# A change to a kernel

A Trainium2 kernel in raw Bass. Each change is traced through the code before it is run; then its result is given, and at the end why.

## The inputs

From the reference program:

~~~python
D_MODEL = 1024
BATCH = 1
SEQ = 256
DEPTH = 2
D_MIX = 2 * D_MODEL
SSD_WIDTH = D_MIX // 2
SSD_HEAD_DIM = 64
SSD_HEADS = SSD_WIDTH // SSD_HEAD_DIM
SSD_GROUPS = 2
SSD_STATE = 64
SSD_CONV = 4
SSD_CHUNK = 128
D_XBC = SSD_WIDTH + 2 * SSD_GROUPS * SSD_STATE
D_SSD_IN = SSD_WIDTH + D_XBC + SSD_HEADS
MLSTM_WIDTH = D_MIX // 4
MLSTM_HEAD_DIM = 128
MLSTM_HEADS = MLSTM_WIDTH // MLSTM_HEAD_DIM
MLSTM_CONV = 4
MLSTM_CHUNK = 128
D_MLSTM_IN = 2 * MLSTM_WIDTH + 2 * MLSTM_HEADS
RWKV_WIDTH = D_MIX // 4
RWKV_HEAD_DIM = 64
RWKV_HEADS = RWKV_WIDTH // RWKV_HEAD_DIM
RWKV_DECAY_RANK = 64
RWKV_AAA_RANK = 64
RWKV_GATE_RANK = 128
D_RWKV_IN = 3 * RWKV_WIDTH + RWKV_DECAY_RANK + RWKV_AAA_RANK + RWKV_GATE_RANK
D_IN = D_SSD_IN + D_MLSTM_IN + D_RWKV_IN
D_FF = 2816
FFN_HALF = 0.5
EPS = 1e-6
RWKV_GN_EPS = 64e-5
_first_inputs = first_inputs
_narrow_inputs = first_inputs
DEPTH_2 = 1
ATTN_WIDTH = D_MODEL // 2
CONV_WIDTH = D_MODEL - ATTN_WIDTH
HEAD_DIM = 64
CONV_K = 3
def setup_inputs(seed=0):
    out = dict(first_inputs(seed))
    for name, value in second_inputs(seed + 1).items():
        if name != "x":
            out[name + "_2"] = value
    return out
def setup_inputs(seed=0):
    import zlib
    import numpy as np
    out = dict(_drawn_inputs(seed))
    spreads = {}
    factors = {}
    for name, (base, spread) in spreads.items():
        noise = np.random.default_rng([zlib.crc32(name.encode()), seed]).standard_normal(out[name].shape)
        drawn = base * np.exp(spread * noise) if base else spread * noise
        out[name] = jnp.asarray(drawn.astype(out[name].dtype))
    for name, factor in factors.items():
        out[name] = (out[name] * factor).astype(out[name].dtype)
    return out
~~~

## The kernel

This version passes the check below. Parts that the changes do not touch are left out, as marked.

~~~python
from contextlib import ExitStack
import numpy as np
import concourse.bass as bass
from concourse import mybir
F32 = mybir.dt.float32
I32 = mybir.dt.int32
F32R = mybir.dt.float32r
ALU = mybir.AluOpType
ACT = mybir.ActivationFunctionType
AX = mybir.AxisListType
T = 256
D = 1024
# ... lines 13 to 24 left out
def columns(spec):
    at, out = 0, {}
# ... lines 27 to 36 left out
LC, LN = columns(LAYER_SPEC)
# ... lines 38 to 46 left out
CC, CN = columns(CONST_SPEC)
def in_parts(name, what):
    return name != "w_ada_2" and not (name == "w_in" and what[1] >= EARLY)
def blocks():
# ... lines 51 to 62 left out
    out.extend(("w_in_2", 0, ("two", n)) for n in range(12))
    out.extend(("w_out_2", 0, ("two", n)) for n in range(4))
    ffn("w_up_2", "w_down_2", 0)
# ... lines 66 to 72 stand in the diff
        self.sem, self.n, self.at = sem, 0, {}
    def up(self, *event):
        self.n += 1
        if event:
            self.at[event] = self.n
        return self.sem, 1
    def on(self, *event):
        return self.sem, self.at[event] if Signal.known else 1
    def last(self):
        return self.sem, self.n
    def clear(self):
        self.n, self.at = 0, {}
class Blank:
    def wait_ge(self, sem, n):
        return self
    def then_inc(self, sem, n):
        return self
    def matmul(self, *a, **k):
        return self
    def transpose(self, *a, **k):
        return self
    def activation(self, *a, **k):
        return self
    def tensor_tensor(self, *a, **k):
        return self
    def tensor_scalar(self, *a, **k):
        return self
    def scalar_tensor_tensor(self, *a, **k):
        return self
# ... lines 102 to 109 left out
    def memset(self, *a, **k):
        return self
# ... lines 112 to 115 left out
        self.do, self.passed = engine, {}
    def wait_ge(self, sem, n):
        if n > self.passed.get(id(sem), 0):
            self.passed[id(sem)] = n
            self.do.wait_ge(sem, n)
def in_turns(steps, turns, needs):
# ... lines 122 to 131 stand in the diff
        assert len(out) > before, done
# ... lines 133 to 151 stand in the diff
            return done["rwkv"] == steps["rwkv"]
        if s == "fin" and k == 0:
# ... lines 154 to 163 stand in the diff
                return all(done[n] == steps[n] for n in [*lanes, "scan", "proj", "ssd"])
            if k == 4:
                return done["fin"] == steps["fin"]
        return True
    return in_turns(steps, turns, needs)
def second_order_of(steps):
    attends = [f"att{j}" for j in range(4)]
    turns = ["proj", "conv", *attends, "norm1", "norm0", "first"]
    def needs(s, k, done):
        if s == "conv":
            return done["proj"] >= 2 * (20 + k) + 2
        if s in attends:
            return done["proj"] >= 24
        if s == "norm1" and k == 0:
            return done["conv"] == steps["conv"]
        if s == "norm0" and k == 0:
            return all(done[n] == steps[n] for n in attends)
        if s == "first":
# ... lines 182 to 184 left out
def hybrid_kernel(nc, xin, wst, lp, sp2, cst, out):
    ctx = ExitStack()
    with ctx:
        def sb(name, shape, dt=F32):
# ... lines 189 to 198 left out
        p_pe, p_act, p_dve, p_pool = sig("p_pe"), sig("p_act"), sig("p_dve"), sig("p_pool")
        s_pe, s_act, s_dve, s_pool = sig("s_pe"), sig("s_act"), sig("s_dve"), sig("s_pool")
        r_pe, r_act, r_dve, r_pool = sig("r_pe"), sig("r_act"), sig("r_dve"), sig("r_pool")
        l_pe, l_act, l_dve = ([sig(f"l_{n}{j}") for j in range(4)] for n in ("pe", "act", "dve"))
        d_pe, d_act, d_dve, d_pool = sig("d_pe"), sig("d_act"), sig("d_dve"), sig("d_pool")
# ... lines 204 to 211 left out
        bank = [ctx.enter_context(nc.psum_tensor(f"bank{i}", [128, 512], F32)) for i in range(8)]
# ... lines 213 to 217 left out
        C = sb("C", [128, CC["gs"]])
# ... lines 219 to 221 left out
        TT2 = sb("TT2", [128, 3, T])
# ... lines 223 to 227 left out
        with ExitStack() as part_a:
# ... lines 229 to 236 left out
            MS = sa("MS", [128, 2192])
# ... lines 238 to 244 left out
            XC = sa("XC", [128, 12, T])
            RW = sa("RW", [128, 8 * T])
            Y = sa("Y", [128, 16, T])
        with ExitStack() as part_d:
# ... lines 249 to 252 left out
            XEr, BIGr, _, XMr, _, XCr = (sr(n, list(q.shape)) for n, q in (
# ... lines 254 to 275 left out
        ident = C[:, CC["id"]:CC["id"] + 128]
# ... lines 277 to 280 left out
        m0 = C[:, CC["m0"]:CC["m0"] + 128]
        def lpc(name, i=0, p=slice(0, 128)):
            return LP[p, LC[name] + i:LC[name] + i + 1]
# ... lines 284 to 291 left out
        turn = {i: q for q, i in enumerate(splits)}
# ... lines 293 to 338 left out
            return p_pool.on("ada", what[1] // 12, what[1] % 12 + 8) if name == "w_ada_2" else p_pe.on("tile", l, 2 * what[1] + 1)
# ... lines 340 to 365 left out
        def dve_rsqrt(e, signal, src, n, scale, bias, at, event, floor=False):
# ... lines 367 to 450 left out
        def pe_ffn(e, f):
            gu, dn, l = ffn_names(f)
            for j in range(NF):
# ... lines 454 to 463 left out
                for h in range(2):
                    for k in range(KT):
                        if j + h == 0:
                            e.wait_ge(*x_low_on(f, k))
                        at = k * 256 + h * 128
# ... lines 469 to 482 left out
            for n in range(KT):
# ... lines 484 to 487 left out
                for h in range(2):
                    q = turn_of(dn, l, ("rows", n, h))
                    e.wait_ge(*low_on(q))
                    for k in range(11):
# ... lines 492 to 494 left out
                        m = three(e, b[:, 0:T], q, slice(k * 128, k * 128 + 128), HH[:, kk, :], HL[:, kk, :], kk == 0, kk == NF - 1)
                    m.then_inc(*f_pe.up("dn", f, n, h))
        def act_hidden(e, f, j):
            e.wait_ge(*f_dve.on("h", f, j))
            e.do.activation(HH[:, j, :], HT[:, j % 3, :], ACT.Copy).then_inc(*f_act.up("hh", f, j))
        def act_ffn(e, f):
# ... lines 501 to 506 stand in the diff
                if f == 4:
                    if j >= 2:
                        e.wait_ge(*f_dve.on("conv", j - 2))
# ... lines 510 to 513 left out
                    e.do.activation(FP[:, 2 * (j % 2):2 * (j % 2) + 2, 2:T + 2], b[:, :].rearrange("p (a t) -> p a t", a=2),
                                    ACT.Copy).then_inc(*f_act.up())
                    if j >= 2:
                        e.wait_ge(*f_dve.on("h", f, j - 2))
                    e.do.activation(FA[:, j % 2, :], b[:, T:2 * T], ACT.Identity, scale=spc("fw", 110 + j), bias=spc("fb", 22 + j)).then_inc(*f_act.up())
                    if j >= 3:
                        e.wait_ge(*f_pool.on("hl", f, j - 3))
                    e.do.activation(HT[:, j % 3, :], b[:, 0:T], ACT.Identity, scale=spc("fw", 88 + j), bias=spc("fb", j)).then_inc(*f_act.up("taken", f, j))
# ... lines 522 to 571 left out
        def dve_conv(e, j):
            q = FP[:, 2 * (j % 2):2 * (j % 2) + 2, :]
            e.wait_ge(*f_act.on("taken", 4, j))
            for d, ch, a, event in ((FA[:, j % 2, :], 22 + j, 1, "conv_g"), (HT[:, j % 3, :], j, 0, "conv")):
                e.do.scalar_tensor_tensor(d, q[:, a, 0:T], spc("fw", ch), d, ALU.mult, ALU.add).then_inc(*f_dve.up())
                e.wait_ge(*f_dve.last())
                e.do.scalar_tensor_tensor(d, q[:, a, 1:T + 1], spc("fw", 44 + ch), d, ALU.mult, ALU.add).then_inc(*f_dve.up(event, j))
        def dve_ffn(e, f):
            gu, dn, l = ffn_names(f)
            if f == 4:
                e.wait_ge(*b_act.on("xnh2", 0))
                e.do.memset(FP[:, :, 0:2], 0.0).then_inc(*f_dve.up("pads"))
# ... lines 584 to 589 stand in the diff
                    continue
                if f < 4 and j == 1:
# ... lines 592 to 599 left out
            for n in range(KT):
                for h in range(2):
                    if h == 1:
# ... lines 603 to 609 left out
                        if f < 3:
                            e.wait_ge(*f_act.on("xnh", f, n))
                            e.do.scalar_tensor_tensor(XNL[:, n, :], X[:, n, :], lpc("n1" if f == 1 else "nm", n), XNH[:, n, :].bitcast(F32),
                                                   ALU.mult, ALU.subtract).then_inc(*f_dve.up("xnl", f, n))
# ... lines 614 to 651 left out
        p64 = slice(0, 64)
        rate, mst, scl, w0h, a0h, oka, mid, gf1, m2 = (KP[:, a:b] for a, b in (
            (0, 1), (1, 2), (2, 14), (14, 18), (18, 22), (22, 26), (26, 42), (42, 50), (50, 54)))
        def conved(ch):
            return XC[:, ch, :] if ch < 8 else BC[:, ch - 8, :] if ch < 10 else XC[:, ch - 2, :]
        def tile_bank(i):
            return bank[2 + i % 4] if i < 14 else bank[i % 2]
        def ada_at(i):
            return (i - 4) // 2 if i % 2 == 0 and i >= 20 else None
        def is_conv(i):
# ... lines 662 to 669 stand in the diff
            return i % 2 == 1 and i // 2 < EARLY - AHEAD
        def pe_proj(e, l):
            f = 2 * l
            for i in range(43):
                n, s, b = i // 2, i % 2, tile_bank(i)
                for half in range(2):
                    if i < 40 and half == 0:
                        if i < 4:
                            e.wait_ge(*f_dve.on("add", f, 2 + i))
                        elif i < 14:
                            e.wait_ge(*p_dve.on("first", l, i - 4))
                        elif i < 16:
                            e.wait_ge(*p_act.on("rstd", l))
                        else:
                            e.wait_ge(*p_act.on("first", l, i - 2))
                            if ada_at(i - 2) is not None:
                                e.wait_ge(*p_dve.on("ada", l, ada_at(i - 2)))
                        if n < EARLY:
                            e.wait_ge(*low_on(turn_of("w_in", l, ("two", n))))
                        else:
                            e.wait_ge(*landed(place["w_in", l, ("two", n)]))
                            e.wait_ge(*p_dve.on("normed", l, 4))
                    if i < 40:
                        for kt in range(4 * half, 4 * half + 4):
                            at = slice(kt * 256 + s * 128, kt * 256 + s * 128 + 128)
                            if n < EARLY:
                                if i == 0:
                                    e.wait_ge(*f_dve.on("xnl", f, kt))
                                m = three(e, b[:, 0:T], turn_of("w_in", l, ("two", n)), at, XNH[:, kt, :], XNL[:, kt, :], kt == 0, kt == KT - 1)
                            else:
                                wt = ring[:, place["w_in", l, ("two", n)] % NSLOT, :]
                                m = e.do.matmul(b[:, 0:T], wt[:, at], XN[:, kt, :], start=kt == 0, stop=kt == KT - 1)
                        if half:
                            m.then_inc(*p_pe.up("tile", l, i))
                    if half and i == 0:
                        e.wait_ge(*f_pool.on("sum", f, KT - 2))
# ... lines 706 to 712 stand in the diff
                    if half and ada_at(i) is not None:
                        n = ada_at(i)
                        if i >= 40:
                            e.wait_ge(*p_act.on("first", l, 38))
                            e.wait_ge(*p_dve.on("ada", l, n - 1))
                        e.wait_ge(*p_pool.on("ada", l, n))
                        for s in range(2):
                            m = e.do.matmul(bank[0][:, 256 + s:257 + s], AD[:, n % 2, 128 * s:128 * s + 128], ones[:, 0:1], start=True, stop=True)
                        m.then_inc(*p_pe.up("ada", l, n))
                    yield
        def act_proj(e, l):
            for i in range(43):
# ... lines 725 to 731 stand in the diff
                    e.wait_ge(*p_dve.on("second", l, i - 2))
                    e.do.activation(TT2[:, (i - 2) % 3, :], conved(channel(i - 2)), ACT.Tanh).then_inc(*p_act.up("third", l, i - 2))
                if is_conv(i) or is_gate(i):
                    e.wait_ge(*p_pe.on("tile", l, i))
                    if ada_at(i) is not None:
                        e.wait_ge(*p_pe.on("ada", l, ada_at(i)))
                if is_conv(i):
                    e.wait_ge(*p_dve.on("start", l))
                    if i >= 18:
# ... lines 741 to 749 stand in the diff
        def dve_first(e, l, i):
            e.wait_ge(*p_pe.on("tile", l, i))
            e.wait_ge(*p_act.on("rstd", l))
            e.do.tensor_tensor(UP[:, i % 3, 1:T + 1], tile_bank(i)[:, 0:T], ACC[:, :], ALU.mult).then_inc(*p_dve.up("first", l, i))
        def dve_second(e, l, i):
            if i < 14:
                o = us[:, i, :]
                e.wait_ge(*p_pool.on("sub", l, i))
                e.do.scalar_tensor_tensor(o, o, lpc("mu", i), UP[:, i % 3, 1:T + 1], ALU.mult, ALU.add).then_inc(*p_dve.up("second", l, i))
# ... lines 759 to 773 stand in the diff
                else:
                    e.do.tensor_scalar(Y[:, o, :], q, 0.5, 0.5, ALU.mult, ALU.add).then_inc(*p_dve.up("second", l, i))
        def dve_start(e, l):
            e.wait_ge(*landed_lp(l))
            e.do.memset(XM[:, :, 0:3], 0.0).then_inc(*p_dve.up())
            e.do.memset(UP[:, :, 0:1], 0.0).then_inc(*p_dve.up())
            for i in range(3):
                e.do.memset(RW[64:128, i * T:i * T + T], 0.0).then_inc(*p_dve.up())
            e.do.tensor_scalar(LP[:, LC["sw"]:LC["sn"]], LP[:, LC["sw"]:LC["sn"]], 0.5, None, ALU.mult).then_inc(*p_dve.up("start", l))
            e.wait_ge(*p_dve.last())
        def dve_proj(e, l):
            for i in range(43):
# ... lines 786 to 788 left out
                if i == 0:
                    e.wait_ge(*p_pe.on("sums", l))
                    dve_rsqrt(e, p_dve, bank[0][:, 0:2], 2, 1.0 / D, EPS, 0, ("rstd", l))
# ... lines 792 to 821 left out
        def pool_proj(e, l):
            for step in range(86):
# ... lines 824 to 836 left out
                    e.do.tensor_tensor(AD[:, n % 2, :], wt[:, 0:256], wt[:, 256:512], ALU.add).then_inc(*p_pool.up("ada", l, n))
                n = (step - 4) // 4
                if 8 <= n < 20:
                    at = place["w_ada_2", 0, ("two", 12 * l + n - 8)]
# ... lines 841 to 851 left out
        cum2, ex2, nmm2 = (RW[:, i * T:i * T + T] for i in range(3))
        up = UP[:, :, :].rearrange("p n t -> p (n t)")
# ... lines 854 to 859 left out
        def colv(c, i):
            return COL[:, c * 192 + i * 64:c * 192 + i * 64 + 64]
        def pe_scan(e, l):
# ... lines 863 to 865 left out
            for name, o in (("wdf", b[0:64, 0:T]), ("wig", b[0:64, T:2 * T])):
                for kt in range(KT):
                    at = LC[name] + kt * 64
# ... lines 869 to 992 left out
        def dve_scan(e, l):
# ... lines 994 to 1039 left out
            e.do.tensor_tensor(ex, nmm, cum, ALU.subtract).then_inc(*s_dve.up("rows", l))
            yield
            yield
            for h in range(4):
                yield
                yield
                e.wait_ge(*s_act.on("wi", l, h))
                for c in range(2):
                    e.do.scalar_tensor_tensor(wT[:, c, :], b[:, c * 128:c * 128 + 128], colv(c, 2)[:, 32 + h:33 + h], m0, ALU.add,
# ... lines 1049 to 1051 left out
                e.wait_ge(*s_act.on("ww", l, h))
# ... lines 1053 to 1061 left out
                e.wait_ge(*s_act.on("den", l, h))
                e.do.tensor_tensor(den, den, emt, ALU.max).then_inc(*s_dve.up())
                e.wait_ge(*s_dve.last())
                e.do.reciprocal(den, den).then_inc(*s_dve.up())
# ... lines 1066 to 1072 stand in the diff
            yield
            yield
            yield
# ... lines 1076 to 1078 left out
            for h in range(4):
                o = Y[:, 8 + h, :]
                e.wait_ge(*s_pe.on("rstd rows", l, h // 2))
                e.do.scalar_tensor_tensor(o, o, lpc("mn", h), b[:, h % 2 * T:h % 2 * T + T], ALU.mult, ALU.mult).then_inc(*s_dve.up("normed", l, h))
                if h % 2:
                    dve_y_low(e, s_act, s_dve, l, 8 + h)
# ... lines 1085 to 1091 left out
        def dve_y_low(e, high, signal, l, k):
            yh, yl = y_parts(k)
            e.wait_ge(*high.on("yh", l, k))
            e.do.tensor_tensor(yl, Y[:, k, :], yh.bitcast(F32), ALU.subtract).then_inc(*signal.up("yl", l, k))
# ... lines 1096 to 1117 left out
        def pe_rwkv(e, l):
# ... lines 1119 to 1129 left out
            for j in range(4):
                e.wait_ge(*r_act.on("lora", l, j))
                at = LC["gup"] + 128 * j
# ... lines 1133 to 1248 left out
        half = (slice(0, 64), slice(64, 128))
# ... lines 1250 to 1258 left out
        def key_rows(j, which, c):
            at = 128 * j + 64 * which
# ... lines 1261 to 1266 left out
        def pe_lane(e, l, j):
# ... lines 1268 to 1307 left out
            for c in range(4):
# ... lines 1309 to 1329 left out
                at = 256 + 64 * c
# ... lines 1331 to 1368 left out
        def dve_lane(e, l, j):
# ... lines 1370 to 1396 left out
            for c in range(4):
                at = 3 * j + min(c, 2)
# ... lines 1399 to 1449 left out
        def dve_fin(e, l):
# ... lines 1451 to 1459 left out
            e.do.tensor_copy(frx.rearrange("p (n d) -> p n d", d=64), rn.unsqueeze(2).to_broadcast([128, 16, 64])).then_inc(*r_dve.up("heads rx", l))
            yield
            for j in range(4):
                q, o = yv[:, j, :], Y[:, 12 + j, :]
# ... lines 1464 to 1470 left out
        def pool_fin(e, l):
            for _ in range(3):
# ... lines 1473 to 1476 left out
        cb = MS[:, 0:512].rearrange("p (n l) -> p n l", n=4)
        bt, dte, S0 = MS[:, 512:640], MS[:, 640:656], MS[:, 656:1168]
        m4s = [MS[:, 1168:1680], MS[:, 1680:2192]]
# ... lines 1480 to 1486 stand in the diff
            e.wait_ge(*f_dve.on("add", 2 * l, 7))
            for g in range(2):
                for c in range(2):
                    s, pg, o = c * 128, slice(64 * g, 64 * g + 64), (2 * c + g) * 128
                    if g > c:
                        e.wait_ge(*d_pe.last())
                    e.do.matmul(b[:, o:o + 128], Bf[pg, s:s + 128], Cf[pg, s:s + 128], start=True, stop=True).then_inc(*d_pe.up("cb", l))
            yield
            e.wait_ge(*d_act.on("cb", l))
            e.do.transpose(b[:, 0:128], Bf[:, 0:128], ident).then_inc(*d_pe.up("bt", l))
            yield
# ... lines 1498 to 1508 stand in the diff
                    yield
                if c == 0:
                    yield
                    e.wait_ge(*d_dve.on("xe", l))
                    for g in range(2):
# ... lines 1514 to 1550 stand in the diff
                    for i in range(4):
                        s = T * i + c * 128
# ... lines 1553 to 1569 stand in the diff
            for c in range(2):
                yield
                yield
# ... lines 1573 to 1601 stand in the diff
            yield
            e.wait_ge(*s_act.on("cols", l))
            e.wait_ge(*p_pe.on("tile", l, 13))
            e.do.tensor_tensor(dte, COL[:, 384:400], colv(0, 0)[:, 0:16], ALU.subtract).then_inc(*d_dve.up("dte", l))
            yield
            for c in range(2):
# ... lines 1608 to 1615 stand in the diff
                    yield
                if c == 0:
                    e.wait_ge(*d_act.on("dte", l))
                    e.wait_ge(*d_dve.last())
                    e.do.tensor_tensor(xe.rearrange("p (h d) -> p h d", h=16), xd.rearrange("p (h d) -> p h d", h=16),
                                       dte.unsqueeze(2).to_broadcast([128, 16, 64]), ALU.mult).then_inc(*d_dve.up("xe", l))
# ... lines 1622 to 1663 stand in the diff
            yield
            e.wait_ge(*d_pe.on("rstd rows", l))
            for k in range(8):
                e.do.scalar_tensor_tensor(Y[:, k, :], Y[:, k, :], lpc("sn", k), b[:, k // 4 * T:k // 4 * T + T], ALU.mult, ALU.mult).then_inc(
                    *d_dve.up("normed", l, k))
# ... lines 1669 to 1676 stand in the diff
            yield
        def out_turn(l, n):
            return turn_of("w_out", l, ("deep", n))
        def act_ahead(e, l):
            for n in range(3):
                if n == 0:
                    for j in range(4):
                        e.wait_ge(*l_pe[j].on("Y", l, 3))
                    e.wait_ge(*s_dve.on("normed", l, 3))
# ... lines 1686 to 1691 left out
        def dve_ahead(e, l):
            for n in range(3):
                if n == 0:
                    for j in range(4):
                        e.wait_ge(*l_pe[j].on("Y", l, 3))
# ... lines 1697 to 1703 left out
        def pe_out_part(e, l, n, i0, i1):
            q = out_turn(l, n)
            for i in range(i0, i1):
# ... lines 1707 to 1709 left out
                m = three(e, bank[n][:, 0:T], q, slice(k * 128, k * 128 + 128), yh, yl, i == 0, i == 15)
            if i1 == 16:
                m.then_inc(*o_pe.up(l, n))
        def pe_ahead(e, l):
            yield
# ... lines 1715 to 1721 stand in the diff
        def pe_out(e, l):
            for n in range(KT):
                if n >= 2:
                    e.wait_ge(*low_on(out_turn(l, n)))
                    e.wait_ge(*(r_dve.on("y", l, n - 2) if n < 6 else s_dve.on("normed", l, 3) if n == 6 else d_dve.on("normed", l, 7)))
                pe_out_part(e, l, n, 12 if n < 2 else 0, 16)
        def act_out(e, l):
            for n in range(KT):
# ... lines 1730 to 1733 left out
                e.do.activation(XNH[:, n, :], X[:, n, :], ACT.Copy, scale=lpc("n2", n)).then_inc(*o_act.up("xnh", l, n))
                act_high(e, out_turn(l, n) + AHEAD)
        def dve_out(e, l):
            for n in range(KT):
                e.wait_ge(*o_pe.on(l, n))
                e.do.tensor_tensor(X[:, n, :], bank[n][:, 0:T], X[:, n, :], ALU.add).then_inc(*o_dve.up("add", l, n))
                e.wait_ge(*o_act.on("xnh", l, n))
                e.do.scalar_tensor_tensor(XNL[:, n, :], X[:, n, :], lpc("n2", n), XNH[:, n, :].bitcast(F32), ALU.mult, ALU.subtract).then_inc(
# ... lines 1742 to 1748 left out
        def dve_condition(e):
            e.wait_ge(s_sp, 16)
            e.do.tensor_copy(MOD[:, 56:64], SP2[:, SC["c"]:SC["c"] + 8]).then_inc(*m_dve.up("c"))
            e.wait_ge(*m_act.on("tanh"))
            e.do.tensor_scalar(MOD[:, 56:64], MOD[:, 56:64], 0.5, None, ALU.mult).then_inc(*m_dve.up())
            e.wait_ge(*m_dve.last())
            e.do.scalar_tensor_tensor(MOD[:, 48:56], MOD[:, 48:56], 1.0, MOD[:, 56:64], ALU.add, ALU.mult).then_inc(*m_dve.up("mod"))
        def act_condition(e):
            e.wait_ge(*m_dve.on("c"))
            e.do.activation(MOD[:, 48:56], MOD[:, 56:64], ACT.Tanh, scale=0.5).then_inc(*m_act.up("tanh"))
# ... lines 1759 to 1811 left out
        def pe_project2(e):
            for i in range(24):
# ... lines 1814 to 1818 left out
                for k in range(KT):
# ... lines 1820 to 1826 left out
                    else:
                        at = k * 256 + s * 128
# ... lines 1829 to 1996 left out
        def pe_out2_part(e, m, k0, k1):
            q = turn_of("w_out_2", 0, ("two", m // 2))
            for k in range(k0, k1):
                yh, yl = y2_parts(k)
                e.wait_ge(*(n_dve if k % 2 else n_pool)[k // 4].on("yl", k % 4))
                at = k * 256 + m % 2 * 128
# ... lines 2003 to 2055 left out
                e.do.scalar_tensor_tensor(X[:, k, :], X2[:, k, :], g2[:, k:k + 1], bank[7][:, 0:T], ALU.mult, ALU.mult).then_inc(*b_dve.up("normed", k))
# ... lines 2057 to 2100 left out
        orders = [None] * (DEPTH + 1)
# ... lines 2102 to 2114 left out
            pe_norm_x2(e, "end")
        def scalar(e):
            act_begin(e)
# ... lines 2118 to 2124 stand in the diff
                act_ffn(e, 2 * l + 1)
            act_begin2(e)
            together(orders[DEPTH], scalar_strands(e, DEPTH))
            act_out2(e)
            act_norm_mid(e)
            act_ffn(e, 4)
        def vector(e):
# ... lines 2132 to 2139 stand in the diff
                if l == DEPTH - 1:
                    dve_scales(e)
                dve_ffn(e, 2 * l + 1)
# ... lines 2143 to 2189 left out
        for l in (0, 1, DEPTH):
            steps = {}
# ... lines 2192 to 2206 left out
        def _(engine):
            tensor(Issue(engine))
        @blk.scalar
        def _(engine):
            scalar(Issue(engine))
        @blk.vector
        def _(engine):
            vector(Issue(engine))
        @blk.gpsimd
        def _(engine):
            gpsimd(Issue(engine))
        @blk.sync
        def _(engine):
# ... lines 2220 to 2223 left out
def lay_weights(w):
    plan = blocks()
    out = np.zeros((len(plan), 128, SLOT), np.float32)
    for i, (name, l, what) in enumerate(plan):
        a = w[name][l]
        kind = what[0]
        rows = a.reshape(-1, 128, a.shape[1])
        if kind == "pair":
            half, j = a.shape[1] // 2, what[1]
# ... lines 2233 to 2238 left out
        else:
            n = what[1]
            if name == "w_in":
                cols = [IN_TILES[2 * n], IN_TILES[2 * n + 1]]
            else:
                cols = [256 * n, 256 * n + 128]
# ... lines 2245 to 2297 left out
    def put(name, v, at=0):
# ... lines 2299 to 2334 left out
~~~

## The check

Each version is built for the chip and then run in the instruction-level simulator with its race detector on. The run must end, and the outputs must be finite and agree with the reference within bounds. A version can fail by a data race, a semaphore race, a deadlock, NaN or inf, wrong values, a read of memory that it has not written, or a refusal by the build. The simulator fills memory that was never written with NaN and refuses most reads of bytes that still belong to an earlier tile.

## Change 1, to the kernel above

~~~diff
--- before.py
+++ after.py
@@ -66,7 +66,7 @@
     return out
 SSD_X, SSD_DT, ML0, ML_IF, RW0 = 1024, 2304, 2320, 3344, 3352
 IN_TILES = ([RW0 + 128 * i for i in range(14)] + [ML0 + 128 * i for i in range(4)] + [2048, 2176]
-            + [SSD_X + 128 * i for i in range(8)] + [128 * i for i in range(8)] + [ML0 + 512 + 128 * i for i in range(4)])
+            + [SSD_X + 128 * i for i in range(8)] + [ML0 + 512 + 128 * i for i in range(4)] + [128 * i for i in range(8)])
 class Signal:
     known = False
     def __init__(self, sem):
@@ -122,10 +122,7 @@
     done, out = dict.fromkeys(steps, 0), []
     while any(done[s] < steps[s] for s in steps):
         before = len(out)
-        for turn in turns:
-            s = turn.split()[0]
-            if s != turn and not done["rwkv"] == steps["rwkv"]:
-                continue
+        for s in turns:
             if done[s] < steps[s] and needs(s, done[s], done):
                 out.append(s)
                 done[s] += 1
@@ -133,19 +130,17 @@
     return out
 def order_of(steps):
     lanes = [f"lane{j}" for j in range(4)]
-    turns = ["proj", "rwkv", "lane0", "lane1", "proj again", "lane2", "lane3", "scan", "ssd", "fin", "ahead"]
-    def conv_done(i):
+    turns = ["proj", "rwkv", "lane0", "proj", "lane1", "ssd", "lane2", "scan", "lane3", "ssd", "fin", "ahead"]
+    def tile_done(i):
         return 2 * (i + 3) + 2
-    def gate_done(o):
-        return 2 * (29 + o) + 2
     def needs(s, k, done):
         if s == "scan":
             if k == 0:
                 return done["proj"] >= 16
             if k in (10, 18, 26, 34):
-                return done["proj"] >= conv_done(14 + (k - 10) // 8)
+                return done["proj"] >= tile_done(14 + (k - 10) // 8)
             if k == 42:
-                return done["proj"] >= gate_done(11)
+                return done["proj"] >= tile_done(31)
         if s == "rwkv" and k == 0:
             return done["proj"] >= 30 and done["scan"] >= 10
         if s in lanes:
@@ -154,10 +149,10 @@
             return all(done[n] == steps[n] for n in lanes)
         if s == "ssd":
             if k == 0:
-                return done["scan"] >= 10 and done["proj"] >= conv_done(19)
+                return done["scan"] >= 11 and done["proj"] >= tile_done(19)
             if k in (2, 3):
-                return done["proj"] >= conv_done(19 + 4 * (k - 1))
-            if k == 6:
+                return done["proj"] >= tile_done(23 + 4 * (k - 2))
+            if k == 24:
                 return done["proj"] == steps["proj"]
         if s == "ahead":
             if k == 0:
@@ -501,6 +496,8 @@
             gu, dn, l = ffn_names(f)
             for j in range(NF):
                 act_high(e, turn_of(gu, l, ("pair", j)) + AHEAD)
+                if f == 0 and j == 8:
+                    act_condition(e)
                 if f < 4 and j == 1:
                     e.wait_ge(*f_pe.on("rows", f))
                     e.do.activation(ACC[:, :], bank[7][:, 0:T], ACT.Copy).then_inc(*f_act.up("rstd", f))
@@ -584,6 +581,8 @@
                 e.wait_ge(*f_dve.last())
             for j in range(NF):
                 dve_low(e, turn_of(gu, l, ("pair", j)) + AHEAD)
+                if f == 0 and j == 8:
+                    dve_condition(e)
                 if f < 4 and j == 0:
                     e.wait_ge(*f_pe.on("sums", f))
                     dve_rsqrt(e, f_dve, bank[6][:, 0:2], 2, 1.0 / D, EPS, 0, ("rstd", f))
@@ -662,8 +661,13 @@
             return 14 <= i < 28
         def is_gate(i):
             return 28 <= i < 40
+        def gate(i):
+            return i - 20 if i < 32 else i - 32
         def channel(i):
             return i - 4 if i < 18 else i - 10 if i < 20 else i - 20
+        def taps(i):
+            ch = channel(i)
+            return ("sw", ch, "sb", 10) if ch < 10 else ("mw", ch - 10, "mb", 4)
         def padded(i):
             return XM[:, i - 14, :] if i < 18 else XP[:, i % 3, :]
         def split_at(i):
@@ -706,7 +710,7 @@
                         e.wait_ge(*f_act.on("sq", f, KT - 1))
                         e.wait_ge(*f_dve.on("add", f, 0))
                         pe_rstd_sums(e, p_pe, ("sums", l), bank[0], [(ACC[:, :], SQ[:, 1, :])])
-                    if half and i == 1:
+                    if half and i == 2:
                         e.wait_ge(*p_dve.on("rstd", l))
                         e.wait_ge(*f_dve.on("add", f, 1))
                         pe_rows(e, p_pe, ("rows", l), bank[1], row)
@@ -725,7 +729,7 @@
                 yield
                 if split_at(i):
                     act_high(e, turn_of("w_in", l, ("two", i // 2)) + AHEAD)
-                if i == 1:
+                if i == 2:
                     e.wait_ge(*p_pe.on("rows", l))
                     e.do.activation(ACC[:, :], bank[1][:, 0:T], ACT.Copy).then_inc(*p_act.up("rstd", l))
                 if is_conv(i - 2):
@@ -741,9 +745,12 @@
                         e.wait_ge(*p_dve.on("xpads", l))
                     if i >= 21:
                         e.wait_ge(*p_dve.on("second", l, i - 3))
-                    e.do.activation(padded(i)[:, 3:T + 3], tile_bank(i)[:, 0:T], ACT.Copy).then_inc(*p_act.up("first", l, i))
+                    wn, wb, bn, nt = taps(i)
+                    e.do.activation(padded(i)[:, 3:T + 3], tile_bank(i)[:, 0:T], ACT.Copy).then_inc(*p_act.up())
+                    e.do.activation(conved(channel(i)), tile_bank(i)[:, 0:T], ACT.Identity, scale=lpc(wn, 3 * nt + wb), bias=lpc(bn, wb)).then_inc(
+                        *p_act.up("first", l, i))
                 if is_gate(i):
-                    e.do.activation(Y[:, i - 28, :], tile_bank(i)[:, 0:T], ACT.Copy, scale=0.5).then_inc(*p_act.up())
+                    e.do.activation(Y[:, gate(i), :], tile_bank(i)[:, 0:T], ACT.Copy, scale=0.5).then_inc(*p_act.up())
                     e.wait_ge(*p_dve.on("fourth" if i < 31 else "second", l, i - 3))
                     e.do.activation(TT2[:, i % 3, :], tile_bank(i)[:, 0:T], ACT.Tanh, scale=0.5).then_inc(*p_act.up("first", l, i))
                 yield
@@ -759,15 +766,15 @@
             elif i < 28:
                 ch, q = channel(i), padded(i)
                 o = conved(ch)
-                wn, wb, bn, nt = ("sw", ch, "sb", 10) if ch < 10 else ("mw", ch - 10, "mb", 4)
+                wn, wb, bn, nt = taps(i)
                 e.wait_ge(*p_act.on("first", l, i))
-                e.do.tensor_scalar(o, q[:, 3:T + 3], lpc(wn, 3 * nt + wb), lpc(bn, wb), ALU.mult, ALU.add).then_inc(*p_dve.up())
                 for tap in range(3):
-                    e.wait_ge(*p_dve.last())
+                    if tap:
+                        e.wait_ge(*p_dve.last())
                     e.do.scalar_tensor_tensor(o, q[:, tap:tap + T], lpc(wn, tap * nt + wb), o, ALU.mult, ALU.add).then_inc(
                         *(p_dve.up("second", l, i) if tap == 2 else p_dve.up()))
             else:
-                o, q = i - 28, TT2[:, i % 3, :]
+                o, q = gate(i), TT2[:, i % 3, :]
                 e.wait_ge(*p_act.on("first", l, i))
                 if o < 8:
                     e.do.scalar_tensor_tensor(Y[:, o, :], q, 1.0, Y[:, o, :], ALU.add, ALU.mult).then_inc(*p_dve.up("second", l, i))
@@ -1066,7 +1073,7 @@
                 e.wait_ge(*s_dve.last())
                 e.do.tensor_tensor(conved(10 + h), b[:, 0:256], den, ALU.mult).then_inc(*s_dve.up("h", l, h))
                 yield
-            e.wait_ge(*p_dve.on("second", l, 39))
+            e.wait_ge(*p_dve.on("second", l, 31))
             e.wait_ge(*s_dve.last())
             for h in range(4):
                 e.do.tensor_tensor(Y[:, 8 + h, :], Y[:, 8 + h, :], hs[:, h, :], ALU.mult).then_inc(*s_dve.up("y", l))
@@ -1480,7 +1487,6 @@
         xd, xe = XE[:, 0:1024], XE[:, 1024:2048]
         ces = [xe[:, 512 * g:512 * g + 512].rearrange("p (h l) -> p h l", h=4) for g in range(2)]
         Bf, Cf = BC[:, 0, :], BC[:, 1, :]
-        pair_bank = (bank[7], bank[0])
         def pe_ssd(e, l):
             b = bank[7]
             e.wait_ge(*p_dve.on("fourth", l, 19))
@@ -1498,11 +1504,12 @@
             for c in range(2):
                 s = c * 128
                 for hf in range(2):
-                    if c:
-                        e.wait_ge(*(d_dve.on("xd", l, c, 0) if hf else d_dve.on("mix", l, 0, 1, 0)))
+                    if hf:
+                        e.wait_ge(*d_dve.on("xd", l, c, 0))
                     else:
+                        e.wait_ge(*(d_dve.on("mix", l, 0, 3) if c else d_act.on("bt", l)))
+                    if c == 0:
                         e.wait_ge(*p_dve.on("fourth", l, 23 + 4 * hf))
-                        e.wait_ge(*(d_dve.on("xd", l, c, 0) if hf else d_act.on("bt", l)))
                     for j in range(4):
                         m = e.do.transpose(b[:, j * 128:j * 128 + 128], XC[:, 4 * hf + j, s:s + 128], ident)
                     m.then_inc(*d_pe.up("xt", l, c, hf))
@@ -1514,37 +1521,31 @@
                         m = e.do.matmul(b[64 * g:64 * g + 64, :], bt[:, 64 * g:64 * g + 64], xe[:, 512 * g:512 * g + 512], start=True, stop=True)
                     m.then_inc(*d_pe.up("S0", l))
                     yield
-                for r in range(2):
+                for i in range(4):
+                    if i:
+                        e.wait_ge(*d_dve.on("mix", l, c, i - 1))
+                    else:
+                        e.wait_ge(*(d_dve.on("xd", l, 1, 1) if c else d_act.on("S0", l)))
+                    for n in range(4):
+                        h = 8 * (n // 2) + 2 * i + n % 2
+                        m = e.do.matmul(b[:, n * 128:n * 128 + 128], ident[:, h:h + 1].to_broadcast([128, 128]), cum2[:, s:s + 128],
+                                        start=True, stop=True)
+                    m.then_inc(*d_pe.up("rows", l, c, i))
+                    yield
+                    e.wait_ge(*d_dve.on("m4", l, c, i))
+                    m4 = m4s[i % 2]
                     for g in range(2):
-                        o = pair_bank[g]
-                        if r:
-                            e.wait_ge(*d_dve.on("mix", l, c, 0, g))
-                        elif g:
-                            e.wait_ge(*(d_dve.on("mix", l, 0, 1, 1) if c else p_dve.on("ada", l, 19)))
-                        else:
-                            e.wait_ge(*(d_dve.on("xd", l, 1, 1) if c else d_act.on("S0", l)))
-                        for i in range(4):
-                            h = 4 * (2 * g + r) + i
-                            m = e.do.matmul(o[:, i * 128:i * 128 + 128], ident[:, h:h + 1].to_broadcast([128, 128]), cum2[:, s:s + 128],
-                                            start=True, stop=True)
-                        m.then_inc(*d_pe.up("rows", l, c, r, g))
+                        o = [b[64 * hh:64 * hh + 64, g * 128:g * 128 + 128] for hh in range(2)]
+                        for hh in range(2):
+                            h, n = 8 * g + 2 * i + hh, 2 * g + hh
+                            m = e.do.matmul(o[hh], xd[:, h * 64:h * 64 + 64], m4[:, n * 128:n * 128 + 128], start=True, stop=c == 0)
+                        if c:
+                            for hh in range(2):
+                                at = (2 * i + hh) * 64
+                                m = e.do.matmul(o[hh], S0[:, at:at + 64], ces[g][:, 2 * (i % 2) + hh, :], start=False, stop=True)
+                    m.then_inc(*d_pe.up("mix", l, c, i))
                     yield
-                    yield
-                    yield
-                    for g in range(2):
-                        e.wait_ge(*d_dve.on("m4", l, c, r, g))
-                        if c == 0 and r == 0 and g == 0:
-                            e.wait_ge(*d_dve.on("xd", l, 0, 1))
-                        for i in range(4):
-                            h = 4 * (2 * g + r) + i
-                            po = 64 * (h % 2)
-                            o = pair_bank[g][po:po + 64, (i // 2) * 128:(i // 2) * 128 + 128]
-                            m = e.do.matmul(o, xd[:, h * 64:h * 64 + 64], m4s[g][:, i * 128:i * 128 + 128], start=True, stop=c == 0)
-                            if c:
-                                m = e.do.matmul(o, S0[:, (h % 8) * 64:(h % 8) * 64 + 64], ces[g][:, i, :], start=False, stop=True)
-                        m.then_inc(*d_pe.up("mix", l, c, r, g))
-                    yield
-                    yield
+            yield
             for g in range(2):
                 e.wait_ge(*d_act.on("sq", l, g))
                 for c in range(2):
@@ -1553,17 +1554,18 @@
                         m = e.do.matmul(b[:, 2 * g + c:2 * g + c + 1], (xd, xe)[g][:, s:s + 128], ones[:, 0:1], start=i == 0, stop=i == 3)
             m.then_inc(*d_pe.up("sums", l))
             yield
-            yield
             e.wait_ge(*d_dve.on("rstd", l))
             pe_rows(e, d_pe, ("rstd rows", l), b, SM[:, 132:136])
             yield
+            yield
         def act_ssd(e, l):
+            b = bank[7]
             e.wait_ge(*d_pe.on("cb", l))
             e.wait_ge(*p_pe.on("tile", l, 13))
-            e.do.activation(MS[:, 0:512], bank[7][:, :], ACT.Copy).then_inc(*d_act.up("cb", l))
+            e.do.activation(MS[:, 0:512], b[:, :], ACT.Copy).then_inc(*d_act.up("cb", l))
             yield
             e.wait_ge(*d_pe.on("bt", l))
-            e.do.activation(bt, bank[7][:, 0:128], ACT.Copy).then_inc(*d_act.up("bt", l))
+            e.do.activation(bt, b[:, 0:128], ACT.Copy).then_inc(*d_act.up("bt", l))
             e.wait_ge(*d_dve.on("dte", l))
             e.do.activation(dte, dte, ACT.Exp).then_inc(*d_act.up("dte", l))
             yield
@@ -1573,29 +1575,29 @@
                 if c == 0:
                     yield
                     e.wait_ge(*d_pe.on("S0", l))
-                    e.do.activation(S0, bank[7][:, :], ACT.Copy).then_inc(*d_act.up("S0", l))
+                    e.do.activation(S0, b[:, :], ACT.Copy).then_inc(*d_act.up("S0", l))
                     yield
-                for r in range(2):
-                    yield
-                    for g in range(2):
-                        pg = slice(64 * g, 64 * g + 64)
-                        e.wait_ge(*d_dve.on("rows", l, c, r, g))
-                        e.do.activation(m4s[g], m4s[g], ACT.Exp).then_inc(*d_act.up("m4", l, c, r, g))
-                        if c:
-                            e.do.activation(ces[g][pg, :, :], pair_bank[g][pg, :].rearrange("p (h l) -> p h l", h=4), ACT.Exp).then_inc(
-                                *d_act.up("ce", l, r, g))
-                    yield
-                    yield
+                for i in range(4):
+                    m4 = m4s[i % 2]
+                    if c:
+                        e.wait_ge(*d_pe.on("rows", l, c, i))
+                        for g in range(2):
+                            pg, n = slice(64 * g, 64 * g + 64), 2 * (i % 2)
+                            e.do.activation(ces[g][pg, n:n + 2, :], b[pg, 256 * g:256 * g + 256].rearrange("p (h l) -> p h l", h=2), ACT.Exp).then_inc(
+                                *d_act.up("ce", l, i))
+                    e.wait_ge(*d_dve.on("rows", l, c, i))
+                    e.do.activation(m4, m4, ACT.Exp).then_inc(*d_act.up("m4", l, c, i))
                     yield
                     yield
             for g in range(2):
-                e.wait_ge(*d_dve.on("mix", l, 1, 1, 1))
+                e.wait_ge(*d_dve.on("gated", l, g))
                 e.do.activation((xd, xe)[g].rearrange("p (n t) -> p n t", t=T), Y[:, 4 * g:4 * g + 4, :], ACT.Square).then_inc(*d_act.up("sq", l, g))
             yield
             yield
             for k in range(8):
                 e.wait_ge(*d_dve.on("normed", l, k))
                 e.do.activation(y_parts(k)[0], Y[:, k, :], ACT.Copy).then_inc(*d_act.up("yh", l, k))
+            yield
             yield
         def dve_ssd(e, l):
             b = bank[7]
@@ -1608,8 +1610,6 @@
                 s = c * 128
                 for hf in range(2):
                     e.wait_ge(*d_pe.on("xt", l, c, hf))
-                    if c:
-                        e.wait_ge(*d_pe.on("mix", l, 0, 1, 1))
                     e.do.tensor_tensor(xd[:, 512 * hf:512 * hf + 512].rearrange("p (h d) -> p h d", h=8), b[:, :].rearrange("p (h d) -> p h d", h=8),
                                        colv(c, 1)[:, 8 * hf:8 * hf + 8].unsqueeze(2).to_broadcast([128, 8, 64]), ALU.mult).then_inc(
                                            *d_dve.up("xd", l, c, hf))
@@ -1622,42 +1622,37 @@
                     yield
                     e.wait_ge(*d_pe.on("S0", l))
                     e.do.memset(xe[64:128, 0:512], 0.0).then_inc(*d_dve.up())
-                    e.do.memset(xe[0:64, 512:1024], 0.0).then_inc(*d_dve.up())
+                    e.do.memset(xe[0:64, 512:1024], 0.0).then_inc(*d_dve.up("zeros", l))
                     yield
-                for r in range(2):
+                for i in range(4):
+                    m4 = m4s[i % 2]
+                    e.wait_ge(*d_pe.on("rows", l, c, i))
+                    for n in range(4):
+                        h = 8 * (n // 2) + 2 * i + n % 2
+                        e.do.scalar_tensor_tensor(m4[:, n * 128:n * 128 + 128], b[:, n * 128:n * 128 + 128], colv(c, 0)[:, h:h + 1], m0,
+                                                  ALU.subtract, ALU.min).then_inc(*d_dve.up("rows", l, c, i))
+                    if c:
+                        e.wait_ge(*d_act.on("ce", l, i))
+                        for g in range(2):
+                            pg, n = slice(64 * g, 64 * g + 64), 2 * (i % 2)
+                            ce = ces[g][pg, n:n + 2, :]
+                            e.do.tensor_tensor(ce, ce, Cf[pg, 128:256].unsqueeze(1).to_broadcast([64, 2, 128]), ALU.mult).then_inc(*d_dve.up())
+                    e.wait_ge(*d_act.on("m4", l, c, i))
+                    m4 = m4.rearrange("p (g h l) -> p g h l", g=2, h=2)
+                    e.do.tensor_tensor(m4, m4, cb[:, 2 * c:2 * c + 2, :].unsqueeze(2).to_broadcast([128, 2, 2, 128]), ALU.mult).then_inc(
+                        *d_dve.up("m4", l, c, i))
+                    yield
+                    e.wait_ge(*d_pe.on("mix", l, c, i))
                     for g in range(2):
-                        m4 = m4s[g]
-                        e.wait_ge(*d_pe.on("rows", l, c, r, g))
-                        e.wait_ge(*s_act.on("cols", l))
-                        for i in range(4):
-                            h = 4 * (2 * g + r) + i
-                            e.do.scalar_tensor_tensor(m4[:, i * 128:i * 128 + 128], pair_bank[g][:, i * 128:i * 128 + 128], colv(c, 0)[:, h:h + 1], m0,
-                                                      ALU.subtract, ALU.min).then_inc(*d_dve.up("rows", l, c, r, g))
+                        o = XC[:, 4 * g + i, s:s + 128]
+                        e.do.scalar_tensor_tensor(o, o, lpc("sd", 4 * g + i), b[:, g * 128:g * 128 + 128], ALU.mult, ALU.add).then_inc(
+                            *d_dve.up("mix", l, c, i))
                     yield
-                    yield
-                    for g in range(2):
-                        pg = slice(64 * g, 64 * g + 64)
-                        if c:
-                            ceq = ces[g][pg, :, :]
-                            e.wait_ge(*d_act.on("ce", l, r, g))
-                            e.do.tensor_tensor(ceq, ceq, Cf[pg, 128:256].unsqueeze(1).to_broadcast([64, 4, 128]), ALU.mult).then_inc(*d_dve.up())
-                        m4 = m4s[g].rearrange("p (h l) -> p h l", h=4)
-                        e.wait_ge(*d_act.on("m4", l, c, r, g))
-                        e.do.tensor_tensor(m4, m4, cb[:, 2 * c + g, :].unsqueeze(1).to_broadcast([128, 4, 128]), ALU.mult).then_inc(
-                            *d_dve.up("m4", l, c, r, g))
-                    yield
-                    yield
-                    for g in range(2):
-                        q, p = 2 * g + r, m4s[g][:, 0:256]
-                        e.wait_ge(*d_pe.on("mix", l, c, r, g))
-                        for jj in range(2):
-                            j = 2 * q + jj
-                            e.do.scalar_tensor_tensor(p[:, jj * 128:jj * 128 + 128], XC[:, j, s:s + 128], lpc("sd", j),
-                                                      pair_bank[g][:, jj * 128:jj * 128 + 128], ALU.mult, ALU.add).then_inc(*d_dve.up())
-                        e.wait_ge(*d_dve.last())
-                        yo = Y[:, 2 * q:2 * q + 2, s:s + 128]
-                        e.do.tensor_tensor(yo, yo, p.rearrange("p (n t) -> p n t", n=2), ALU.mult).then_inc(*d_dve.up("mix", l, c, r, g))
-                    yield
+            e.wait_ge(*p_dve.on("second", l, 39))
+            e.wait_ge(*d_dve.last())
+            for g in range(2):
+                yo = Y[:, 4 * g:4 * g + 4, :]
+                e.do.tensor_tensor(yo, yo, XC[:, 4 * g:4 * g + 4, :], ALU.mult).then_inc(*d_dve.up("gated", l, g))
             yield
             e.wait_ge(*d_pe.on("sums", l))
             dve_rsqrt(e, d_dve, b[:, 0:4], 4, 1.0 / 512, EPS, 128, ("rstd", l))
@@ -1669,8 +1664,9 @@
                 if k % 2:
                     dve_y_low(e, d_act, d_dve, l, k)
             yield
+            yield
         def pool_ssd(e, l):
-            for _ in range(30):
+            for _ in range(27):
                 yield
             for k in (0, 2, 4, 6):
                 pool_y_low(e, d_act, d_pool, l, k)
@@ -1715,7 +1711,9 @@
             yield
             for n in range(2):
                 e.wait_ge(*low_on(out_turn(l, n)))
-                e.wait_ge(*(d_dve.on("normed", l, 7) if n == 0 else p_act.on("first", l, 39)))
+                e.wait_ge(*p_act.on("first", l, 38 + n))
+                if n == 0:
+                    e.wait_ge(*p_dve.on("ada", l, 19))
                 pe_out_part(e, l, n, 0, 12)
                 yield
             yield
@@ -2118,7 +2116,6 @@
             for l in range(DEPTH):
                 act_ffn(e, 2 * l)
                 if l == 0:
-                    act_condition(e)
                     act_masks(e)
                 together(orders[l], scalar_strands(e, l))
                 act_out(e, l)
@@ -2132,8 +2129,6 @@
             dve_begin(e)
             for l in range(DEPTH):
                 dve_ffn(e, 2 * l)
-                if l == 0:
-                    dve_condition(e)
                 dve_start(e, l)
                 together(orders[l], vector_strands(e, l))
                 dve_out(e, l)
~~~

### Trace

1. Hunks in order.
- `IN_TILES`: mLSTM gate tiles move to 28..31, SSD gates to 32..39.
- `in_turns`/`order_of`: new turn list, thresholds through `tile_done`.
- `act_ffn`/`dve_ffn`: `act_condition`/`dve_condition` move to f == 0, j == 8 (MOD, m_act, m_dve).
- `gate`, `taps`: new helpers.
- `pe_proj`/`act_proj`: rstd rows move to i == 2 (bank[1], ACC).
- Conv: the first tap moves from DVE to ACT, which now writes XC/BC.
- Gates: Y index through `gate(i)`.
- Scan: waits for p_dve second 31.
- SSD: pair rounds over banks 7 and 0 become four rounds i over bank 7 (m4s, ces, XC, Y, d_* signals).
- `pool_ssd`: 27 yields.
- `pe_ahead`: other waits for banks 0 and 1.

2. Gate indices. `gate(28)`=8, `gate(31)`=11, `gate(32)`=0, `gate(39)`=7. The columns at 28..31 are ML0+512 onward, and those at 32..39 are 128*i. `dve_second` takes the silu form for o < 8 and 0.5/0.5 otherwise, so both kinds keep their formula. TT2 at i=30 waits for fourth 27, at i=31 for second 28. The scan reads Y[8..11], last written by second 31, the event it now awaits. These agree.

3. Rows at i == 2. Does DVE blocking in `dve_first(0)` starve PE tile 2? Tile 2 needs f_dve add 4, issued in the earlier `dve_ffn`, and the low part of pair 1. That part is made AHEAD pairs earlier; AHEAD's value is left out. `act_ahead` and `dve_ahead` prepare three, which suggests it was made earlier still. ACT calls `act_high` at odd i only, so no new wait precedes rows at i=2. PE first needs first 0 at tile 4, after rows. Bank 1 is reused by tile 15, which waits for rstd. No cycle appears in the printed lines.

4. First tap on ACT. For i=14, `taps` gives ("mw",0,"mb",4) and XC[:,8]. For i=18 it gives ("sw",8,"sb",10) and BC[:,0]. For i=27 it gives channel 7. The scale is column 3*nt+wb, the same one the removed DVE line read. ACT waits for `p_dve.on("start", l)`, so the halved sw values are in place. DVE waits for "first", the later of two ACT increments on a strict FIFO engine, so both padded data and o are ready. Taps 1 and 2 wait for `last()`. Tap 0 depends on nothing DVE has just written. PE reuses the bank only after "first", which covers both bank reads. Old XC readers of layer 0 precede start of layer 1. [P,1] scale and bias are legal for ACT.

5. Condition move. ACT at j=8 has already issued `act_high(8+AHEAD)` and then waits for m_dve "c". DVE at j=8 does `dve_low`, which needs that high part, then gives "c", then waits for tanh. Neither waits for later work of the other. s_sp depends on a sync DMA whose place is left out.

6. Do the SSD strands still agree in steps?
- PE: 2 + (2+2+8) + (2+8) = 24, then the empty step, sums, rows and a trailing one: 28.
- ACT: 24 + 2 + 2 = 28.
- DVE: 24, then gated, rsqrt, normed and a trailing one: 28.
- Pool: 27 + 1 = 28.

The old PE count was 2+14+12+3 = 31, against pool's 30+1, so the formula holds.

7. Thresholds. Step 0 uses tiles 18 and 19, and `tile_done(19)`=46. Step 2 transposes XC 0..3, tiles 20..23, threshold `tile_done(23)`. Step 3 uses tile 27. Step 24 is DVE's gated, which waits for second 39, and it requires all proj steps. Scan step 42 needs second 31, `tile_done(31)`=70. The ACT square in step 24 waits for gated of the same step; gated does not wait for ACT. No circular wait follows.

8. Round c=0, i=0. PE waits for d_act S0, then writes four [128,128] rows to b: heads 0,1,8,9 for n=0..3. DVE waits for rows and writes m4s[0]; ACT waits for d_dve rows and takes exp. DVE waits for m4, then multiplies by cb[0:2] broadcast over h. The free shape [2,2,128] fits m4's n=2g+hh. PE waits for m4 and writes o at partitions 64hh, columns 128g. Channel 4g+i holds heads 8g+2i and +1, so DVE's mix adds the right block to XC. Before i=1 PE waits for mix i=0. At i=3 the heads are 6,7,14,15.

9. Round c=1. xt(1,0) waits for mix(0,3). The transposes read columns 128:256, while c=0 mixes changed only 0:128. xd(1,0) is written after xt(1,0), and PE matmuls complete in order, so the reads by mix(0,3) are past. ces use n=0..1 for even i and 2..3 for odd. ACT at i=2 waits for rows(1,2), which follows mix(1,1). S0 at (2i+hh)*64 is the head within the group. The halves zeroed by the memsets stay zero, because ACT and DVE write only `pg`.

10. Accumulation bits in c=1: hh=0 starts, hh=1 starts, then both accumulate. The start of hh=1 touches quadrants 2 and 3 and hh=0 owns 0 and 1. The Trainium skill's PSUM page says the clear is per bank and written quadrant, so hh=0 keeps its bits. Group g=1 starts only after g=0 has finished. That closes.

11. Bank 7 between ACT and DVE. For c=1, ACT waits only for `d_pe.on("rows", l, c, i)` and reads b for ce, while DVE reads b after the same event. The old text made ACT wait for d_dve rows first. Both are reads, so no data is altered, but the same PSUM page counts read against read from two engines as a collision on silicon. PE's next write waits for m4, which follows both reads. Whether the check reports two reads is not fixed by the printed lines. Passing code has a similar place: tile 38's ACT read of bank 0 waits for p_pe ada, the event that also releases the ada columns of that bank, but DVE's ada wait is left out.

12. Gating and end. DVE waits for second 39 and `d_dve.last()` before Y *= XC. ACT squares into xd/xe after gated, which follows the last mix, so PE has finished with XE. `pe_ahead` n=0 writes bank 0 after first 38 and ada 19, bank 0's last readers now that SSD has left it; n=1 waits for first 39. Dropping normed 7 is covered only if `pe_out_part` waits for its y parts (lines left out). The storage of `y_parts` is left out too. Event names used in printed lines all exist; `"zeros"` is unused.

13. Weighing. Indices, step counts, write orders and accumulation hold. The riskiest new access is ACT's ce read of bank 7 beside DVE's rows read. The later PE write is closed by `e.wait_ge(*d_dve.on("m4", l, c, i))`, and only a read-read bank rule in the check could object. The forecast is a pass, with a bank conflict as the chief alternative.

Verdict before the run: it passes the check (chance of passing: 64 in 100).

### Result

The version failed with a data race.

~~~text
PsumBankConflict: PSUM bank conflict (core 0): Activation READ(bank7) and the earlier DVE READ(bank7) both use PSUM bank 7, partitions 0-31, and nothing orders them: the earlier instruction is DVE instruction #503 and engine Activation is only synchronized with DVE instructions through #499.
Prior Instruction I-17869 : DVE TensorScalarPtr out=[dt.float32@MS_set+1552:[[2192, 128], [1, 128]]] in=[dt.float32@bank7_set+384:[[512, 128], [1, 128]], dt.float32@COL_set+201:[[512, 128], [1, 1]], dt.float32@C_set+514:[[642, 128], [1, 128]]] op0=AluOpType.subtract reverse0=False op1=AluOpType.min reverse1=False apply_transpose=False is_tensor_scalar_addr=False is_scalar_tensor_tensor=True is_tensor_tensor_scan=False negate_second_output=False  update:S[d_dve]++1
Current Instruction I-14922 : ACT Activation wait:S[d_pe]>=19 out=[dt.float32@XE_set+1024:[[2048, 64], [1, 256]]] in=[dt.float32@bank7_set:[[512, 64], [1, 256]], 0, 1, 0] func=ActivationFunctionType.Exp  update:S[d_act]++1
~~~

## Why change 1 failed

Another version passed the same check. Against the failing version:

~~~diff
--- before.py
+++ after.py
@@ -1579,14 +1579,13 @@
                     yield
                 for i in range(4):
                     m4 = m4s[i % 2]
+                    e.wait_ge(*d_dve.on("rows", l, c, i))
+                    e.do.activation(m4, m4, ACT.Exp).then_inc(*d_act.up("m4", l, c, i))
                     if c:
-                        e.wait_ge(*d_pe.on("rows", l, c, i))
                         for g in range(2):
                             pg, n = slice(64 * g, 64 * g + 64), 2 * (i % 2)
                             e.do.activation(ces[g][pg, n:n + 2, :], b[pg, 256 * g:256 * g + 256].rearrange("p (h l) -> p h l", h=2), ACT.Exp).then_inc(
                                 *d_act.up("ce", l, i))
-                    e.wait_ge(*d_dve.on("rows", l, c, i))
-                    e.do.activation(m4, m4, ACT.Exp).then_inc(*d_act.up("m4", l, c, i))
                     yield
                     yield
             for g in range(2):
@@ -1631,16 +1630,16 @@
                         h = 8 * (n // 2) + 2 * i + n % 2
                         e.do.scalar_tensor_tensor(m4[:, n * 128:n * 128 + 128], b[:, n * 128:n * 128 + 128], colv(c, 0)[:, h:h + 1], m0,
                                                   ALU.subtract, ALU.min).then_inc(*d_dve.up("rows", l, c, i))
+                    e.wait_ge(*d_act.on("m4", l, c, i))
+                    m4 = m4.rearrange("p (g h l) -> p g h l", g=2, h=2)
+                    e.do.tensor_tensor(m4, m4, cb[:, 2 * c:2 * c + 2, :].unsqueeze(2).to_broadcast([128, 2, 2, 128]), ALU.mult).then_inc(
+                        *d_dve.up("m4", l, c, i))
                     if c:
                         e.wait_ge(*d_act.on("ce", l, i))
                         for g in range(2):
                             pg, n = slice(64 * g, 64 * g + 64), 2 * (i % 2)
                             ce = ces[g][pg, n:n + 2, :]
-                            e.do.tensor_tensor(ce, ce, Cf[pg, 128:256].unsqueeze(1).to_broadcast([64, 2, 128]), ALU.mult).then_inc(*d_dve.up())
-                    e.wait_ge(*d_act.on("m4", l, c, i))
-                    m4 = m4.rearrange("p (g h l) -> p g h l", g=2, h=2)
-                    e.do.tensor_tensor(m4, m4, cb[:, 2 * c:2 * c + 2, :].unsqueeze(2).to_broadcast([128, 2, 2, 128]), ALU.mult).then_inc(
-                        *d_dve.up("m4", l, c, i))
+                            e.do.tensor_tensor(ce, ce, Cf[pg, 128:256].unsqueeze(1).to_broadcast([64, 2, 128]), ALU.mult).then_inc(*d_dve.up("m4", l, c, i))
                     yield
                     e.wait_ge(*d_pe.on("mix", l, c, i))
                     for g in range(2):
~~~

In chunk c=1, PE's `d_pe.up("rows", l, c, i)` releases two engines together. DVE waits on it and reads bank 7 in four `scalar_tensor_tensor` instructions. ACT waits on the same event and exponentiates `b[pg, 256 * g:256 * g + 256]` into `ces`. ACT's `e.wait_ge(*d_dve.on("rows", l, c, i))` comes only after that read.

The message fits i=0. PE increments are 4 for cb, 1 bt, 2 xt, 1 S0, 8 for the c=0 rounds and 2 xt, so rows(1,0) is 19, the awaited value. `MS_set+1552` is 1168+384, n=3; `COL_set+201` is 192+9, head 9. DVE #503 reads columns from 384 and ACT reads 0 to 255: different columns, one bank, partitions 0-31.

The rule is by bank and quadrant, reads included; the message applies it and the PSUM page states it. The repair puts ACT's wait for DVE's rows, and the m4 exponential, before the `ces` reads. DVE's bank reads are then complete, so it is a cure.

A chip is likely harmed when the reads overlap: the page measured ScalarE-read with VectorE-read raising `PSUM_COLLISION` and mostly returning wrong data. This kernel was not run on one. The earlier kernel waited for `d_dve.on("rows", l, c, r, g)` before each `ces` read.

The trace in hindsight. Step 11 found the exact pair and cited the right rule, then dropped it: "Whether the check reports two reads is not fixed by the printed lines". The check counts bank conflicts as data races, and the cited page includes reads against reads; nothing supported an exemption. Its phrase "no data is altered" is also misleading, since the page says colliding readers mostly get wrong values.

The comparison with tile 38 proved nothing, as the step itself conceded that DVE's wait was unseen. Closing on PE's later write, through `e.wait_ge(*d_dve.on("m4", l, c, i))`, answered another question: it orders a write after both reads, not the two reads against each other. Step 13 repeated that closure and forecast a pass.

The removed ACT line `e.wait_ge(*d_dve.on("rows", l, c, r, g))`, standing ahead of both exponentials, showed before the run what ordering had been lost. The counts in step 6 and the accumulation argument in step 10 hold on recount.

To carry over. When a rewrite lets ScalarE and VectorE both read one PSUM bank after the same TensorE event, look for a wait between the two readers; disjoint columns or both being reads does not excuse its absence within a quadrant.
